# A change to a kernel

A Trainium2 kernel in raw Bass. Each change is traced through the code before it is run; then its result is given, and at the end why.

## The inputs

From the reference program:

~~~python
D_MODEL = 1024
BATCH = 1
SEQ = 512
DEPTH = 1
HG_HEADS = 8
HG_DK = 128
HG_DV = D_MODEL // HG_HEADS
HG_CHUNK = 64
RET_HEADS = 8
RET_DV = D_MODEL // RET_HEADS
RET_DK = RET_DV // 2
RET_CHUNK = 128
ROPE_BASE = 10000.0
EPS = 1e-6
HG_Q = HG_HEADS * HG_DK
HG_V = HG_HEADS * HG_DV
RET_Q = RET_HEADS * RET_DK
RET_V = RET_HEADS * RET_DV
SPLITS = [HG_Q, HG_Q, HG_V, HG_V, RET_Q, RET_Q, RET_V, RET_V, D_MODEL, D_MODEL]
D_IN = sum(SPLITS)
DEPTH_2 = 2
N_A_LAYERS = DEPTH_2 // 2
N_B_LAYERS = DEPTH_2 - N_A_LAYERS
CONV_WIDTH = 31
HEAD_DIM = 64
N_HEADS = D_MODEL // HEAD_DIM
N_KV_HEADS = N_HEADS // 4
GROUP = N_HEADS // N_KV_HEADS
WINDOW = 128
BLOCK = 128
N_BUCKETS = 32
MAX_DISTANCE = 128
D_FF = -(-8 * D_MODEL // (3 * 256)) * 256
NEG_INF = -1e30
_drawn_inputs = setup_inputs
def setup_inputs(seed=0):
    out = dict(first_inputs(seed))
    for name, value in second_inputs(seed + 1).items():
        if name != "x":
            out[name + "_2"] = value
    return out
def setup_inputs(seed=0):
    import zlib
    import numpy as np
    out = dict(_drawn_inputs(seed))
    spreads = {}
    factors = {'norm_g': 3.268,
     'b_ada': 3.12,
     'hg_lb_logits': 7.003,
     'hg_norm_g': 8.0,
     'ret_norm_g': 8.0,
     'conv_b_pw1_2': 3.627,
     'conv_ln_b_2': 3.868,
     'norm_kv_2': 4.274,
     'sinks_2': 8.0}
    for name, (base, spread) in spreads.items():
        noise = np.random.default_rng([zlib.crc32(name.encode()), seed]).standard_normal(out[name].shape)
        drawn = base * np.exp(spread * noise) if base else spread * noise
        out[name] = __import__('jax').numpy.asarray(drawn.astype(out[name].dtype))
    for name, factor in factors.items():
        out[name] = (out[name] * factor).astype(out[name].dtype)
    return out
~~~

## The kernel

This version passes the check below. Parts that the changes do not touch are left out, as marked.

~~~python
from contextlib import ExitStack
import numpy as np
import concourse.bass as bass
from concourse import mybir
F32 = mybir.dt.float32
F32R = mybir.dt.float32r
I32 = mybir.dt.int32
ACT = mybir.ActivationFunctionType
ALU = mybir.AluOpType
AX_X = mybir.AxisListType.X
P = 128
T = 512
D = 1024
KC = D // P
NT = T // P
SLOTS = 4
# ... lines 17 to 19 left out
LEVELS = 7
# ... lines 21 to 23 left out
TAPS = 31
PAD = TAPS - 1
FF_CHUNKS = 22
FF_PARTS = (8, 8, 6)
AH = 16
KVH = 4
HD = 64
BAND = 256
# ... lines 32 to 44 stand in the diff
def tap_schedule():
    stop = {c: SHARED_AT if c == SHARED_CHUNK else TAPS for c in DVE_CHUNKS}
    done, bank, last, order, runs, n = {c: 0 for c in DVE_CHUNKS}, {}, {}, [], [], 0
    free = list(TAP_BANKS)
    for upto in range(1, KC + 1):
        left = sum(stop[c] - done[c] for c in DVE_CHUNKS)
        run = []
        for _ in range(TAP_RUNS[upto - 1] if upto < KC else left):
            new = [c for c in DVE_CHUNKS if c < upto and c not in bank and c not in order]
# ... lines 54 to 60 left out
            n += 1
            if done[c] == stop[c]:
                free.append(bank.pop(c))
                order.append(c)
# ... lines 65 to 72 stand in the diff
def phase_starts():
    sizes = [("pairs", PAIRS * PAIR_CHUNKS), ("w_out", KC), ("pw1", 2 * KC), ("pw2", KC)]
    for layer in range(2):
        if layer == 1:
# ... lines 77 to 79 left out
    at, starts = 0, {}
# ... lines 81 to 85 left out
START, QUADS = phase_starts()
VEC = {}
_at = 0
for _name, _n in (("norm_g", KC), ("b_ada", 3 * KC), ("lb0", KC), ("lb1", KC), ("hg_norm_g", KC),
                  ("ret_norm_g", KC), ("norm_mix", 2 * KC), ("norm_ffn", 2 * KC), ("b_pw1", 2 * KC),
                  ("w_dw", TAPS * KC), ("b_dw", KC), ("ln_g", KC), ("ln_b", KC), ("b_pw2", KC),
                  ("norm_kv", KC), ("norm_final", KC), ("final_g", KC), ("c", KC)):
    VEC[_name] = _at
# ... lines 94 to 101 left out
class Steps:
    def __init__(self, eng, sem):
        self.eng, self.sem = eng, sem
        self.base, self.local, self.i, self.per = 0, 0, None, 0
    def enter(self, i, per):
        self.base, self.local, self.i, self.per = self.base + self.local, 0, i, per
    def leave(self, trips):
        assert self.local == self.per, (self.local, self.per)
        self.base, self.local, self.i, self.per = self.base + trips * self.per, 0, None, 0
# ... lines 111 to 113 left out
        return self.local
    def wait(self, local=None):
        v = self.base + (self.local if local is None else local)
        self.eng.wait_ge(self.sem, v if self.i is None else self.i * self.per + v)
# ... lines 118 to 124 stand in the diff
        def sb(name, shape, dt=F32, where=ctx):
            return where.enter_context(nc.sbuf_tensor(name, shape, dt))
        def sem(name):
            return ctx.enter_context(nc.semaphore(name))
# ... lines 129 to 142 stand in the diff
        ident = sb("ident", [P, P])
        eps_col = sb("eps_col", [P, 1])
        mod = sb("mod", [P, 3 * KC])
        conv_gain = sb("conv_gain", [P, KC])
# ... lines 147 to 150 left out
        hbuf = sb("hbuf", [P, 4, T])
        sink = sb("sink", [P, AH])
        sink_neg = sb("sink_neg", [P, AH])
# ... lines 154 to 158 left out
        first = ExitStack()
# ... lines 160 to 171 left out
        c_wide = sb("c_wide", [P, 2, D], where=ada_mem)
        ada_mem.close()
        mixed = sb("mixed", [P, KC, T], where=first)
        packed = sb("packed", [P, 2, LEVELS, T // 2], where=first)
# ... lines 176 to 184 left out
        unit = sb("unit", [P, 2, T], where=first)
        at_near = sb("at_near", [P, T], where=first)
        at_far = sb("at_far", [P, 6 * P], where=first)
        at_r = sb("at_r", [P, 2, 10 * P], where=first)
# ... lines 189 to 213 stand in the diff
        kT = sb("kT", [P, 2, T], where=attn_mem)
        vtok = sb("vtok", [P, NT, KVH * HD], where=attn_mem)
        qT = sb("qT", [P, 2, T], where=attn_mem)
        scores = sb("scores", [P, 2, NT, BAND], where=attn_mem)
        pT = sb("pT", [P, 2, 2 * NT - 1, P], where=attn_mem)
        attn_mem.close()
        end_mem = ExitStack()
        y = sb("y", [P, KC, T], where=end_mem)
        end_mem.close()
        second.close()
        gps = ctx.enter_context(nc.psum_tensor("gps", [P, SLOTS, T], F32))
        aps = ctx.enter_context(nc.psum_tensor("aps", [P, 4, T], F32))
        shift_at = [aps[:, 1, 0:P], aps[:, 2, 0:P], aps[:, 3, 0:P], gps[:, 3, 0:P]]
        raw_in = [sem(f"raw_in{j}") for j in range(SLOTS)]
        hi_ready = [sem(f"hi_ready{j}") for j in range(SLOTS)]
        lo_ready = [sem(f"lo_ready{j}") for j in range(SLOTS)]
        tile_done = [sem(f"tile_done{j}") for j in range(SLOTS)]
        evicted = [sem(f"evicted{j}") for j in range(SLOTS)]
# ... lines 232 to 236 left out
        tap_added = sem("tap_added")
# ... lines 238 to 245 left out
        hot_in_sem = sem("hot_in_sem")
# ... lines 247 to 277 left out
        m_lo = sem("m_lo")
        rel_full = sem("rel_full")
        rel_copied = sem("rel_copied")
        rel_out = sem("rel_out")
# ... lines 282 to 292 stand in the diff
        conv_sum = sem("conv_sum")
        mean_done = sem("mean_done")
        center_done = sem("center_done")
        s_full = sem("s_full")
# ... lines 297 to 310 left out
        def vcol(name, c=0):
            return vec[:, VEC[name] + c:VEC[name] + c + 1]
# ... lines 313 to 325 left out
        def close(ap, level):
            return ap.rearrange("p (n e h) -> p n e h", e=2, h=(P >> level) // 2)
# ... lines 328 to 346 left out
        def _(sp):
            def load(I, j):
                sp.dma_start(w_raw[:, j, :], weights[bass.ds(I * SLOTS + j, 1)].rearrange("a p c -> p (a c)"))\
                  .then_inc(raw_in[j], 16)
            for c in range(2):
                k = slice(c * KC // 2, (c + 1) * KC // 2)
                sp.dma_start(x0[:, k, :], x_turned.rearrange("(k p) t -> p k t", p=P)[:, k, :]).then_inc(x_in[c], 16)
            for c in range(KC):
                sp.dma_start(ada_w[:, 2 * c:2 * c + 2, :], ada_in[2 * c:2 * c + 2].rearrange("c p k -> p c k"))\
                  .then_inc(ada_loaded[c], 16)
                if c in (2, 4, 6):
                    load(0, c // 2 - 1)
            load(0, 3)
            sp.dma_start(ident[:], ident_in).then_inc(consts_in, 16)
            sp.dma_start(lvl_mask[:], lvl_in.rearrange("p (l c) -> p l c", l=LEVELS)).then_inc(consts_in, 16)
# ... lines 362 to 368 stand in the diff
            for c in range(KC):
                sp.wait_ge(y_ready, c + 1)
                sp.dma_start(outT[c * P:(c + 1) * P, :], y[:, c, :]).then_inc(out_done, 16)
            sp.wait_ge(out_done, 16 * KC)
        @block.gpsimd
        def _(pool):
            TT = nc.gpsimd.tensor_tensor
            for j in range(SLOTS):
                pool.sem_inc(lo_ready[j], 1)
            def w_low(I, j):
                pool.wait_ge(hi_ready[j], I + 1)
                TT(w_lo[:, j, :], w_raw[:, j, :], w_hi[:, j, :].bitcast(F32), ALU.subtract).then_inc(lo_ready[j], 1)
            for c in range(3):
                w_low(0, c)
            with pool.Fori(0, PAIRS) as p:
# ... lines 384 to 386 left out
            for c in range(FIRST_LOW):
                pool.wait_ge(m_hi, c + 1)
                TT(xa_lo[:, c, :], mixed[:, c, :], xa_hi[:, c, :].bitcast(F32), ALU.subtract).then_inc(m_lo, 1)
            w_low(START["w_out"], 3)
            with pool.Fori(START["w_out"] + 1, START["pw1"]) as i:
                for j in range(SLOTS):
# ... lines 393 to 402 stand in the diff
                if i > 1:
                    pool.wait_ge(tap_added, i - 1)
                if c == SHARED_CHUNK and k == SHARED_AT:
                    pool.wait_ge(conv_done, TAPS_END.index(c) + 1)
                TT(conv[:, c, :], conv[:, c, :], products[(i - 1) % len(products)], ALU.add).then_inc(tap_added, 1)
            def taps(first, last):
                for i in range(max(first, 1), last):
                    tap(i)
            pool.wait_ge(both_ready, 1)
            for n in range(3, 2 * KC):
# ... lines 413 to 426 stand in the diff
            TT(total, conv[:, DVE_CHUNKS[0], :], conv[:, POOL_CHUNK, :], ALU.add).then_inc(conv_sum, 1)
            taps(TAPS, len(POOL_TAPS))
            w_low(START["pw2"], 2)
            w_low(START["pw2"], 3)
            with pool.Fori(START["pw2"] + 1, QUADS) as i:
# ... lines 432 to 434 left out
        def _(act):
            own = Steps(act, act_own)
            def w_high(I, j):
                act.wait_ge(raw_in[j], I * 16 + 16)
                act.wait_ge(tile_done[j], I + 1)
                nc.scalar.copy(w_hi[:, j, :], w_raw[:, j, :]).then_inc(hi_ready[j], 1)
            def ahead(I, j):
                if not isinstance(I, int) or I * SLOTS + j + 3 < QUADS * SLOTS:
# ... lines 443 to 448 left out
            def rms_square(n, c, src):
                if c >= 2:
                    act.wait_ge(sum_done, SUMS[n] - KC + c - 1)
                nc.scalar.activation(sq[:, c % 2, :], src, ACT.Square).then_inc(sq_ready, 1)
# ... lines 453 to 456 left out
            def gain_high(dst, c, gain):
                nc.scalar.mul(dst[:, c, :], res[:, c, :], gain(c)).then_inc(xh_ready, 1)
            act.dma_start(vec[:], vec_in).then_inc(vec_loaded, 16)
            act.dma_start(c_wide[:, 0, :], c_in.to_broadcast([P, D])).then_inc(c_loaded, 16)
            nc.scalar.preload_act_table(ACT.Sigmoid)
            act.wait_ge(vec_loaded, 16)
            nc.scalar.activation(c_col[:, 1, :], vec[:, VEC["c"]:VEC["c"] + KC], ACT.Sigmoid).then_inc(c_sig, 1)
# ... lines 464 to 475 left out
            for c in range(KC):
# ... lines 477 to 482 left out
                nc.scalar.activation(xa_hi[:, c, :], hbuf[:, c % 4, :], ACT.Identity, bias=mod[:, c:c + 1]).then_inc(xh_ready, 1)
            with act.Fori(0, PAIRS) as p:
# ... lines 485 to 492 left out
                def decays(e):
# ... lines 494 to 496 left out
                    nc.scalar.activation(hbuf[:, 1, :], cum[:, e, :], ACT.Exp).then_inc(decay_ready, 1)
                def far_scores(e):
                    u = U_LV[e] + 5
                    nc.scalar.copy(at_far[:, 0:3 * P], bank(u)[:, 0:3 * P]).then_inc(taken[u % 4], 1)
                    nc.scalar.copy(at_far[:, 3 * P:], bank(u + 1)[:, 0:3 * P]).then_inc(taken[(u + 1) % 4], 1)
                def head_square(e, r):
                    nc.scalar.activation(hbuf[:, 2 + r, :], bank(U_AV[e][r]), ACT.Square).then_inc(osq_ready, 1)
# ... lines 504 to 515 left out
                for e in range(2):
                    nc.scalar.activation(forget[:, e, :], chunk(e), ACT.Sigmoid).then_inc(evicted[e], 1)
# ... lines 518 to 524 left out
                act.dma_start(gates[:], ret_tab[bass.ds(p, 1)].rearrange("a p n t -> p (a n) t")).then_inc(tabs_in, 16)
                ahead(at(4), 0)
                decays(0)
                def values(c, r):
                    full(at(c + 1), (c + 1) % SLOTS)
                    act.sem_inc(tile_done[c % SLOTS], 1)
                    for n in range(2):
                        b = gps[:, (c + n) % SLOTS, :]
                        nc.scalar.copy(val[:, 2 * n:2 * n + 2, r, :], b.rearrange("p (t v) -> p t v", t=2))\
                          .then_inc(evicted[(c + n) % SLOTS], 1)
                values(4, 0)
                for n in range(2):
                    b = full(at(6 + n), 2 + n)
                    ahead(at(7 + n), (7 + n) % SLOTS)
                    nc.scalar.copy(rqk[:, n, :], b).then_inc(evicted[2 + n], 1)
                    act.wait_ge(evicted[2 + n], at(6 + n) + 2)
# ... lines 541 to 550 left out
                def gate_product(c, e, first):
# ... lines 552 to 557 left out
                    else:
                        act.wait_ge(evicted[(c - 2) % SLOTS], at(c - 2) + 2)
                        nc.scalar.activation(sq[:, e, :], b, ACT.Sigmoid).then_inc(evicted[c % SLOTS], 1)
# ... lines 561 to 579 left out
            act.dma_start(res[:], xT.rearrange("(k p) t -> p k t", p=P)).then_inc(res_in, 16)
            for c in range(KC):
                if c in (0, KC - 1):
                    act.wait_ge(mixed_ready, 2 * PAIRS + (0 if c == 0 else 1))
# ... lines 584 to 591 stand in the diff
                    if c >= first_ahead:
                        ahead(START[phase] + c // SLOTS, c % SLOTS)
                    act.wait_ge(evicted[c % SLOTS], START[phase] + c // SLOTS + 2)
                    if gain is not None:
# ... lines 596 to 599 left out
                    if double is not None:
                        square = nc.scalar.activation(hbuf[:, c % 2, :], res[:, c, :], ACT.Square, scale=double(c))
                    square.then_inc(sq_ready, 1)
            residual("w_out", RMS_FIRST, lambda c: conv_gain[:, c:c + 1], xb_hi, lambda c: vcol("final_g", c))
            act.wait_ge(sum_done, SUMS[RMS_FIRST])
            own.done(nc.scalar.activation(lnv[:], aps[:, 0, :], ACT.Ln, bias=eps_col[:], scale=1.0 / D))
            nc.scalar.activation(rstd[:], lnv[:], ACT.Exp, scale=-0.5)
            nc.scalar.activation(sq[:, 0, :], lnv[:], ACT.Exp, scale=-1.0).then_inc(rstd_ready, 1)
            act.wait_ge(double_ready, 1)
            act.wait_ge(rstd_ready, RMS_FIRST + 1)
            own.done(nc.scalar.activation(lnv[:], sq[:, 1, :], ACT.Ln, bias=eps_col[:], scale=1.0 / D))
# ... lines 611 to 626 stand in the diff
                    src, w = glu[:, c, k:k + T], vcol("w_dw", c + k * KC)
                    if k == 0 or k == SHARED_AT and c == SHARED_CHUNK:
                        act.wait_ge(evicted[2 * (c % 2)], START["pw1"] + c // 2 + 2)
                    if k == 0:
                        nc.scalar.activation(conv[:, c, :], src, ACT.Identity, bias=vcol("b_dw", c), scale=w).then_inc(product, 1)
                    else:
# ... lines 633 to 661 stand in the diff
            def conv_out(m):
# ... lines 663 to 678 stand in the diff
                rms_square(RMS_LN, c, conv[:, c, :])
            rms_finish(RMS_LN, lnv)
            for c in range(KC):
                act.wait_ge(h_ready, KC + c + 1)
                nc.scalar.activation(conv[:, c, :], hbuf[:, c % 4, :], ACT.Silu, bias=vcol("ln_b", c))
                nc.scalar.activation(xa_hi[:, c, :], hbuf[:, c % 4, :], ACT.Silu, bias=vcol("ln_b", c))\
                  .then_inc(xh_ready, 1)
            ffn_gain = lambda layer: lambda c: vcol("norm_ffn", layer * KC + c)
            residual("pw2", RMS_FF0, ffn_gain(0), xb_hi, first_ahead=1)
            rms_finish(RMS_FF0)
            def ffn(layer, hidden, n_next, gain=None, dst=None):
                for part, n in enumerate(FF_PARTS):
                    f0 = layer * FF_CHUNKS + sum(FF_PARTS[:part])
                    with act.Fori(0, n // 2) as i:
                        I = i + START[f"up{layer}{part}"]
                        for m in range(2):
                            ahead(I, 2 * m)
                            act.wait_ge(evicted[2 * m], I + 2)
# ... lines 697 to 699 left out
                            nc.scalar.copy(hidden[:, bass.ds(i * 2 + m, 1), :], hbuf[:, 2 * m:2 * m + 1, :]).then_inc(ff_hi, 1)
# ... lines 701 to 706 left out
            I = START["kv"]
# ... lines 708 to 719 left out
            for t in range(NT):
                ins = nc.scalar.mul(vtok[:, t, :], gps[:, 2 + t // 2, (t % 2) * 2 * P:(t % 2 + 1) * 2 * P], r_col[:, 1, t:t + 1])
                if t % 2:
                    ins.then_inc(evicted[2 + t // 2], 1)
# ... lines 724 to 730 left out
            def attention_high(c):
                act.wait_ge(o_full, c + 1)
                nc.scalar.copy(xb_hi[:, c, :], gps[:, c % SLOTS, :]).then_inc(o_hi, 1)
# ... lines 734 to 757 left out
        def _(dve):
            own = Steps(dve, dve_own)
            TT, TS, STT = nc.vector.tensor_tensor, nc.vector.tensor_scalar, nc.vector.scalar_tensor_tensor
# ... lines 761 to 764 left out
            for j in range(SLOTS):
                dve.sem_inc(evicted[j], 1)
# ... lines 767 to 770 left out
            def x_build(src, gain, hi, lo):
                dve.wait_ge(rstd_ready, RMS_LN + 1)
                def h(c):
                    STT(hbuf[:, c % 4, :], src[:, c, :], gain(c), lnv[:], ALU.mult, ALU.mult).then_inc(h_ready, 1)
                for c in range(3):
                    h(c)
                for c in range(KC):
                    dve.wait_ge(xh_ready, KC * X_PW2 + c + 1)
                    TT(lo[:, c, :], src[:, c, :], hi[:, c, :].bitcast(F32), ALU.subtract).then_inc(x_ready, 1)
                    if c + 3 < KC:
                        h(c + 3)
            def gain_low(b, c, gain, hi, lo):
                dve.wait_ge(xh_ready, KC * b + c + 1)
                STT(lo[:, c, :], res[:, c, :], gain(c), hi[:, c, :].bitcast(F32), ALU.mult, ALU.subtract).then_inc(x_ready, 1)
# ... lines 785 to 793 left out
            TT(lbt[:, 1, :], l1, lbt[:, 2, :], ALU.subtract).then_inc(lb_shift, 1)
# ... lines 795 to 797 left out
            TT(c_col[:, 0, :], vec[:, VEC["c"]:VEC["c"] + KC], c_col[:, 1, :], ALU.mult).then_inc(c_col_ready, 1)
# ... lines 799 to 808 left out
            def scaled_input(c):
# ... lines 810 to 814 left out
                STT(hbuf[:, c % 4, :], x0[:, c, :], mix_gain[:, c:c + 1], rstd[:], ALU.mult, ALU.mult).then_inc(h_ready, 1)
# ... lines 816 to 834 left out
            with dve.Fori(0, PAIRS) as p:
# ... lines 836 to 840 left out
                def was_evicted(c):
                    dve.wait_ge(evicted[c % SLOTS], at(c) + 2)
# ... lines 843 to 847 left out
                def exponents(e):
# ... lines 849 to 852 left out
                    TT(hbuf[:, 0, :].rearrange("p (e a s) -> p e a s", e=2, a=2), view(x, P - 1, [[P + 1, 2], [P, 2], [0, P]]),
                       x.rearrange("p (e a s) -> p e a s", e=2, a=2), ALU.subtract).then_inc(exps_ready, 1)
# ... lines 855 to 910 left out
                def z_gate(c, e, r, gain):
                    dve.wait_ge(gate_sig, p * 4 + (2 * r + e + 1))
                    STT(gates[:, 2 * r + e, :], gps[:, c % SLOTS, :], vdyn(gain, p * 2 + e), sq[:, e, :],
                        ALU.mult, ALU.mult).then_inc(evicted[c % SLOTS], 1)
# ... lines 915 to 925 left out
                for e in range(2):
                    dve.wait_ge(q_sig, p * 2 + (e + 1))
                    TT(q[:, e, :], gps[:, 2 + e, :], sq[:, e, :], ALU.mult).then_inc(evicted[2 + e], 1)
# ... lines 929 to 937 left out
                for e in range(2):
# ... lines 939 to 944 left out
                    dve.sem_inc(lo_ready[c % SLOTS], 1)
# ... lines 946 to 951 left out
                for e in range(2):
                    was_evicted(4 + e)
                    dve.sem_inc(evicted[e], 1)
                dve.wait_ge(tabs_in, p * 16 + 16)
                for n in range(2):
# ... lines 957 to 959 left out
                    TT(rqk[:, n, :], rqk[:, n, :], unit[:, n, :], ALU.add).then_inc(rot_ready, 1)
# ... lines 961 to 976 left out
                def mix(e):
# ... lines 978 to 981 left out
                    TT(out[:, :, :, 1, :], view(a, 3 * P - 1, back), view(b, 3 * P - 1, back), ALU.add).then_inc(mixed_ready, 1)
# ... lines 983 to 1004 left out
            for c in range(FIRST_LOW, KC):
                dve.wait_ge(m_hi, c + 1)
                dve.wait_ge(mixed_ready, 2 * PAIRS + 1)
# ... lines 1008 to 1016 stand in the diff
            def residual(phase, n, scale=None, shift=None, build=None, double=False):
                def add_squares(m):
                    dve.wait_ge(sq_ready, KC * n + m + 1)
                    if m > 1:
                        dve.wait_ge(sq_used, USED[n] + m - 1)
                    ins = TT(lnv[:], sq[:, 0, :] if m == 1 else lnv[:], sq[:, m % 2, :], ALU.add)
                    if double:
                        total = hbuf[:, 2, :]
                        ins = TT(total, hbuf[:, 0, :] if m == 1 else total, hbuf[:, m % 2, :], ALU.add)
                    ins.then_inc(sq_used, 1)
                for c in range(KC):
                    I, j = START[phase] + c // SLOTS, c % SLOTS
                    b = full(I, j)
                    if scale is not None:
                        ins = STT(res[:, c, :], b, scale(c), res[:, c, :], ALU.mult, ALU.add)
                    elif shift is not None:
                        ins = STT(res[:, c, :], b, shift(c), res[:, c, :], ALU.add, ALU.add)
                    else:
                        ins = TT(res[:, c, :], b, res[:, c, :], ALU.add)
                    ins.then_inc(evicted[j], 1)
# ... lines 1037 to 1040 left out
                if build is not None:
                    dve.wait_ge(evicted[SLOTS - 1], START[phase] + KC // SLOTS + 1)
# ... lines 1043 to 1046 left out
            TS(rel_rows[:], aps[0:AH, 3, 0:REACH + 1], -1.0, None, ALU.mult).then_inc(rel_copied, 1)
# ... lines 1048 to 1052 left out
            def normed_residual(c):
                STT(res[:, c, :], res[:, c, :], vcol("final_g", c), rstd[:], ALU.mult, ALU.mult).then_inc(res_ready, 1)
            made_at = {}
            def taps(plan):
                for c, k, b, last in plan:
                    src, w, bank = glu[:, c, k:k + T], vcol("w_dw", c + k * KC), aps[:, b, :]
                    if k == 0:
                        dve.wait_ge(evicted[2 * (c % 2)], START["pw1"] + c // 2 + 2)
                        before = [n for n, d in enumerate(TAPS_END) if bank_of[d] == b and n < TAPS_END.index(c)]
                        if before:
                            dve.wait_ge(conv_done, before[-1] + 1)
                        made_at[c] = own.mark(TS(bank, src, w, vcol("b_dw", c), ALU.mult, ALU.add))
                    else:
                        own.wait(made_at[c])
                        if not last:
                            made_at[c] = own.mark(STT(bank, src, w, bank, ALU.mult, ALU.add))
                        else:
                            STT(conv[:, c, :], src, w, bank, ALU.mult, ALU.add).then_inc(conv_done, 1)
            bank_of = {c: b for run in TAP_PLAN for c, _, b, _ in run}
            def halves_in(c):
                I, j = START["pw1"] + c // 2, 2 * (c % 2)
                TT(conv[:, c, :], full(I, j + 1), lnv[:], ALU.mult).then_inc(evicted[j + 1], 1)
                own.mark(TT(gps[:, j, :], full(I, j), lnv[:], ALU.mult))
                return I, j
# ... lines 1077 to 1083 stand in the diff
                    taps(TAP_PLAN[c - 1][:-2])
                I, j = halves_in(c)
                scaled_at = own.local
                if c > 0:
                    taps(TAP_PLAN[c - 1][-2:])
                gate(c, I, j, scaled_at)
            taps(TAP_PLAN[KC - 1])
            dve.wait_ge(mean_done, 1)
            for c in range(KC):
                STT(conv[:, c, :], aps[:, 1, :], -1.0 / D, conv[:, c, :], ALU.mult, ALU.add).then_inc(center_done, 1)
# ... lines 1094 to 1097 left out
            x_build(conv, lambda c: vcol("ln_g", c), xa_hi, xa_lo)
# ... lines 1099 to 1102 left out
            def ffn(layer, hidden_hi, hidden_lo, norm, n_next, build=None):
                dve.wait_ge(rstd_ready, norm + 1)
                for part, n in enumerate(FF_PARTS):
                    f0 = layer * FF_CHUNKS + sum(FF_PARTS[:part])
                    with dve.Fori(0, n // 2) as i:
                        I = i + START[f"up{layer}{part}"]
                        for m in range(2):
                            h = hbuf[:, 2 * m, :]
                            dve.wait_ge(ff_lo, i * 2 + (f0 + m + 1))
                            TT(sq[:, m, :], full(I, 2 * m), rstd[:], ALU.mult).then_inc(evicted[2 * m], 1)
                            TT(h, full(I, 2 * m + 1), rstd[:], ALU.mult).then_inc(evicted[2 * m + 1], 1)
                            dve.wait_ge(silu_ready, i * 2 + (f0 + m + 1))
                            dve.wait_ge(evicted[2 * m + 1], I + 2)
                            TT(h, h, sq[:, m, :], ALU.mult).then_inc(ff_ready, 1)
                            dve.wait_ge(ff_hi, i * 2 + (f0 + m + 1))
                            TT(hidden_lo[:, bass.ds(i * 2 + m, 1), :], hbuf[:, 2 * m:2 * m + 1, :],
                               hidden_hi[:, bass.ds(i * 2 + m, 1), :].bitcast(F32), ALU.subtract).then_inc(ff_lo, 1)
                    if part < len(FF_PARTS) - 1:
                        with dve.Fori(0, KC // SLOTS) as i:
                            for j in range(SLOTS):
                                r = res[:, bass.ds(i * SLOTS + j, 1), :]
                                full(i + START[f"down{layer}{part}"], j)
                                TT(r, gps[:, j:j + 1, :], r, ALU.add).then_inc(evicted[j], 1)
# ... lines 1126 to 1130 left out
            for j in range(2):
                TT(kT[:, j, :], full(START["kv"], j), rstd[:], ALU.mult).then_inc(evicted[j], 1)
            TS(sink_neg[:], sink[:], -1.0, None, ALU.mult)
            dve.wait_ge(bias_in, 16)
            def queries(c):
                STT(qT[:, c % 2, :], full(START["q"] + c // SLOTS, c % SLOTS), -HD ** -0.5, rstd[:], ALU.mult, ALU.mult)\
                    .then_inc(evicted[c % SLOTS], 1)
# ... lines 1138 to 1157 left out
            def attention_low(c):
                dve.wait_ge(o_hi, c + 1)
                TT(xb_lo[:, c, :], gps[:, c % SLOTS, :], xb_hi[:, c, :].bitcast(F32), ALU.subtract).then_inc(o_lo, 1)
# ... lines 1161 to 1174 left out
            for c in range(KC):
                STT(y[:, c, :], res[:, c, :], vcol("norm_final", c), rstd[:], ALU.mult, ALU.mult).then_inc(y_ready, 1)
        @block.tensor
        def _(pe):
            mm = nc.tensor.matmul
            for j in range(SLOTS):
                pe.sem_inc(tile_done[j], 1)
            def ready(I, j):
                pe.wait_ge(lo_ready[j], I + 2)
                pe.wait_ge(evicted[j], I + 1)
# ... lines 1185 to 1236 left out
            def sum_squares(n, c):
                pe.wait_ge(sq_ready, KC * n + c + 1)
                mm(aps[:, 0, :], ones[:], sq[:, c % 2, :], start=c == 0, stop=c == KC - 1).then_inc(sum_done, 1)
# ... lines 1240 to 1284 left out
            def pair(p):
# ... lines 1286 to 1338 left out
                def attend(e, r):
# ... lines 1340 to 1347 left out
                    for n in range(2):
                        c = (4, 10)[r] + n
                        pe.wait_ge(evicted[c % SLOTS], at(c) + 2)
                    def values(j):
                        return val[:, TURNED[j], r, e * P:(e + 1) * P]
                    if r == 0:
# ... lines 1354 to 1356 left out
                        for j, (n0, n1) in enumerate(((0, 3), (3, 5), (5, 6))):
                            src = at_far[:, n0 * P:n1 * P]
                            if j == 1:
                                src = src.rearrange("p (x s) -> p x s", x=2)
                            last = mm(later(b, j + 1), values(j), src, start=False, stop=j == 2)
                    else:
                        for j in range(NT):
                            o, n = CAUSAL[j]
                            src = at_r[:, e, o:o + n]
                            if j == 2:
                                src = src.rearrange("p (x s) -> p x s", x=2)
                            last = mm(later(b, j), values(j), src, start=j == 0, stop=j == NT - 1)
                    last.then_inc(bank_full[u % 4], 1)
                def head_sum(e, r):
                    u = U_NORM[e][r]
                    pe.wait_ge(osq_ready, p * 4 + (2 * e + r + 1))
                    mm(bank(u), ones[:], hbuf[:, 2 + r, :], start=True, stop=True).then_inc(bank_full[u % 4], 1)
# ... lines 1374 to 1383 left out
                for c in GATE_CHUNKS:
                    pe.wait_ge(evicted[c % SLOTS], at(c - 4) + 2)
# ... lines 1386 to 1417 left out
            def layer_then(phase, quads, x, operand, between):
                I = START[phase]
# ... lines 1420 to 1423 left out
                with pe.Fori(1, quads) as i:
# ... lines 1425 to 1427 left out
            layer("w_out", xa, first=1)
            pe.wait_ge(hot_in_sem, 32)
            pe.wait_ge(rel_copied, 1)
            mm(aps[0:AH, 3, 0:REACH + 1], rel[:], hot[:], start=True, stop=True).then_inc(rel_full, 1)
# ... lines 1432 to 1463 stand in the diff
            layer("pw2", xa, first=SLOTS)
            def ffn(layer_n, b, norm, x, hidden):
                for part, n in enumerate(FF_PARTS):
                    f0 = layer_n * FF_CHUNKS + sum(FF_PARTS[:part])
# ... lines 1468 to 1470 left out
                    else:
                        with pe.Fori(0, n // 2) as i:
# ... lines 1473 to 1476 left out
                    if part < len(FF_PARTS) - 1:
                        with pe.Fori(0, KC // SLOTS) as i:
# ... lines 1479 to 1483 left out
            I = START["kv"]
# ... lines 1485 to 1489 left out
            def band_scores(c):
                pe.wait_ge(evicted[c % SLOTS], START["q"] + c // SLOTS + 2)
# ... lines 1492 to 1571 left out
def weight_stream(w_ada, w_in, w_out, pw1, pw2, w_kv, w_q, w_o, up, down):
# ... lines 1573 to 1579 left out
    hq, hf, hi, hz = 0, KC, 2 * KC, 3 * KC
# ... lines 1581 to 1590 left out
    for c in range(KC):
        out += [cols(pw1, c), cols(pw1, KC + c)]
    out += [cols(pw2, c) for c in range(KC)]
    heads = head_order()
    for layer in range(2):
        if layer == 1:
            out += [cols(w_kv, c) for c in range(4)]
            wq = w_q.reshape(D, AH, HD)[:, heads].reshape(D, D)
            wo = w_o.reshape(AH, HD, D)[heads].reshape(D, D)
# ... lines 1600 to 1604 left out
            out += [cols(down[layer][f * P:(f + n) * P], c) for c in range(KC)]
            f += n
    assert len(out) == QUADS * SLOTS
    return np.stack([chunk(w) for w in out])
# ... lines 1609 to 1614 stand in the diff
def shape_constants():
    lin = np.linspace(0.0, 1.0, RET_DK // 2, dtype=np.float32)
    inv = (np.float32(1.0) / np.power(np.float32(10000.0), lin)).astype(np.float32)
    ang = (np.arange(T, dtype=np.float32)[:, None] * inv[None, :]).astype(np.float32)
    cos, sin = (np.tile(f(ang.astype(np.float64)).T, (2, 1)) for f in (np.cos, np.sin))
    sin[:ROT_HALF] *= -1.0
    tab = np.zeros((PAIRS, P, 4, T))
    t = np.arange(T)
    for h in range(HEADS):
        rows = slice((h % 2) * RET_DK, (h % 2 + 1) * RET_DK)
# ... lines 1625 to 1628 left out
    lvl = np.zeros((P, LEVELS, T // 2), np.int32)
    for level in range(LEVELS):
        size, h = P >> level, (P >> level) // 2
        mask = np.zeros((P, 2 * P // size, 2, h), np.int32)
# ... lines 1633 to 1641 left out
    hot = np.zeros((33, REACH + 1), np.float32)
# ... lines 1643 to 1653 left out
def kernel(**inputs):
    import concourse.bacc as bacc
    from concourse.bass_utils import run_bass_kernel_spmd
    a = {k: np.asarray(v) for k, v in inputs.items()}
    columns = {
        "norm_g": a["norm_g"], "b_ada": a["b_ada"], "lb0": a["hg_lb_logits"][0], "lb1": a["hg_lb_logits"][1],
        "hg_norm_g": a["hg_norm_g"], "ret_norm_g": a["ret_norm_g"], "norm_mix": a["norm_mix_2"],
        "norm_ffn": a["norm_ffn_2"], "b_pw1": a["conv_b_pw1_2"], "w_dw": a["conv_w_dw_2"], "b_dw": a["conv_b_dw_2"],
# ... lines 1662 to 1665 left out
    arrays = {
        "weights": weight_stream(a["w_ada"][0], a["w_in"][0], a["w_out"][0], a["conv_w_pw1_2"][0], a["conv_w_pw2_2"][0],
                                 a["w_kv_2"], a["w_q_2"][0], a["w_o_2"][0], a["ffn_w_up_2"], a["ffn_w_down_2"]),
        "ada_in": ada_chunks(a["w_ada"][0]),
        "c_in": np.ascontiguousarray(a["c"].reshape(1, D)),
        "xT": np.ascontiguousarray(a["x"][0].T),
# ... lines 1672 to 1677 stand in the diff
    nc = bacc.Bacc("TRN2", target_bir_lowering=False, num_devices=1)
    aps = {k: nc.dram_tensor(f"{k}_dram", v.shape, mybir.dt.from_np(v.dtype), kind="ExternalInput").ap()
           for k, v in arrays.items()}
    scratch = nc.dram_tensor("rel_scratch_dram", (AH, P, REACH + 1), F32, kind="Internal").ap()
    outT = nc.dram_tensor("outT_dram", (D, T), F32, kind="ExternalOutput").ap()
    program(nc, rel_scratch=scratch, outT=outT, **aps)
    r = run_bass_kernel_spmd(nc, [{f"{k}_dram": v for k, v in arrays.items()}], core_ids=[0])
    return np.ascontiguousarray(np.asarray(r.results[0]["outT_dram"]).T)[None]
~~~

## The check

Each version is built for the chip and then run in the instruction-level simulator with its race detector on. The run must end, and the outputs must be finite and agree with the reference within bounds. A version can fail by a data race, a semaphore race, a deadlock, NaN or inf, wrong values, a read of memory that it has not written, or a refusal by the build. The simulator fills memory that was never written with NaN and refuses most reads of bytes that still belong to an earlier tile. The race detector takes semaphore waits and drains, with what follows from them, as order. Queue order serves between TensorE's matmuls and transposes, except in the row-tile case below; on another engine it does not order a compute instruction's write after an earlier compute instruction's read, whatever the distance. It also counts as data races, when nothing orders them, two engines on one PSUM bank and 32-partition quadrant, reads included; two matmuls from different row tiles of one tiling mode into one bank and quadrant; and two Pool instructions in which different Q7 cores both read or both write the same 16 partitions, the cores being counted from each operand's start partition. A wait on an engine's compute instruction covers its earlier compute instructions. Most reads of SBUF or PSUM bytes last written under another tensor's name are refused, padding included.

## Change 1, to the kernel above

~~~diff
--- before.py
+++ after.py
@@ -32,13 +32,13 @@
 REACH = 383
 NEG = -1e30
 ADA_CHUNKS = 2 * KC
-DVE_CHUNKS = (0, 2, 3, 4, 5)
+DVE_CHUNKS = (0, 2, 3, 4)
 POOL_CHUNK = 1
 SHARED_CHUNK = 2
-SHARED_AT = 20
-PE_FIRST = 6
+SHARED_AT = 25
+PE_FIRST = 5
 PE_CONV = KC - PE_FIRST
-POOL_TAPS_FROM = 10
+POOL_TAPS_FROM = 6
 POOL_TAPS = [(POOL_CHUNK, k) for k in range(TAPS)] + [(SHARED_CHUNK, k) for k in range(SHARED_AT, TAPS)]
 TAP_BANKS = (0, 2, 3)
 TAP_RUNS = (8, 10, 12, 12, 12, 12, 12)
@@ -65,8 +65,11 @@
         runs.append(run)
     return runs, order
 TAP_PLAN, TAPS_END = tap_schedule()
-TAP_GROUP = 8
-TAP_GROUPS = -(-TAPS // TAP_GROUP)
+FOLD = 4
+TAP_SETS = -(-TAPS // FOLD)
+GROUP = P // FOLD
+SPREAD = (TAP_SETS - 1) * FOLD + T
+GLU = PAD + T + 2
 XB_PAD = 224
 PAIR_CHUNKS = 20
 GATE_CHUNKS = (8, 9)
@@ -118,7 +121,7 @@
     def done(self, ins):
         self.mark(ins)
         self.wait()
-def program(nc, weights, ada_in, c_in, xT, x_turned, vec_in, sinks_in, rel_in, ret_tab, lvl_in, eye_in, tri_in, hot_in, ident_in,
+def program(nc, weights, ada_in, c_in, xT, x_turned, vec_in, sinks_in, rel_in, ret_tab, lvl_in, eye_in, tri_in, hot_in, ident_in, taps_in,
             rel_scratch, outT):
     ctx = ExitStack()
     with ctx:
@@ -129,14 +132,13 @@
         w_raw = sb("w_raw", [P, SLOTS, D])
         w_hi = sb("w_hi", [P, SLOTS, D], F32R)
         w_lo = sb("w_lo", [P, SLOTS, D], F32R)
-        xa_mem = ExitStack()
-        diag_hi = sb("diag_hi", [P, TAP_GROUPS * TAP_GROUP, P], F32R, where=xa_mem)
-        low_mem = ExitStack()
-        diag_lo = sb("diag_lo", [P, TAP_GROUPS * TAP_GROUP, P], F32R, where=low_mem)
-        low_mem.close()
-        x0 = sb("x0", [P, KC, T], where=xa_mem)
-        xa_mem.close()
+        spread_mem = ExitStack()
+        spread = sb("spread", [P, PE_CONV, FOLD, SPREAD], where=spread_mem)
+        spread_mem.close()
         xa_hi = sb("xa_hi", [P, KC, T], F32R)
+        x0_mem = ExitStack()
+        x0 = sb("x0", [P, KC, T], where=x0_mem)
+        x0_mem.close()
         xa_lo = sb("xa_lo", [P, KC, T], F32R)
         vec = sb("vec", [P, VECS])
         ones = sb("ones", [P, P])
@@ -189,25 +191,19 @@
         first.close()
         second = ExitStack()
         sb("line_up", [P, XB_PAD], where=second)
-        turn_mem = ExitStack()
-        turn_hi = sb("turn_hi", [P, TAP_GROUPS * TAP_GROUP, P], F32R, where=turn_mem)
-        turn_lo = sb("turn_lo", [P, TAP_GROUPS * TAP_GROUP, P], F32R, where=turn_mem)
-        turn_mem.close()
         xb_hi = sb("xb_hi", [P, KC, T], F32R, where=second)
         xb_lo = sb("xb_lo", [P, KC, T], F32R, where=second)
         res = sb("res", [P, KC, T], where=second)
+        pack_mem = ExitStack()
+        packs = sb("packs", [P, PE_CONV, FOLD * TAP_SETS, GROUP], where=pack_mem)
+        pack_mem.close()
         bias = sb("bias", [P, AH, BAND], where=second)
         conv_mem = ExitStack()
-        glu = sb("glu", [P, KC, PAD + T], where=conv_mem)
-        early_mem = ExitStack()
-        hot = sb("hot", [33, REACH + 1], where=early_mem)
-        rel = sb("rel", [33, AH], where=early_mem)
-        rel_rows = sb("rel_rows", [AH, REACH + 1], where=early_mem)
-        early_mem.close()
-        glu_hi = sb("glu_hi", [P, 2, PAD + T], F32R, where=conv_mem)
-        glu_lo = sb("glu_lo", [P, 2, PAD + T], F32R, where=conv_mem)
-        tap_hi = sb("tap_hi", [P, TAP_GROUPS * TAP_GROUP, PE_CONV], F32R, where=conv_mem)
-        tap_lo = sb("tap_lo", [P, TAP_GROUPS * TAP_GROUP, PE_CONV], F32R, where=conv_mem)
+        glu = sb("glu", [P, KC, GLU], where=conv_mem)
+        tap_table = sb("tap_table", [P, PE_CONV * FOLD * TAP_SETS + GROUP], where=conv_mem)
+        hot = sb("hot", [33, REACH + 1], where=conv_mem)
+        rel = sb("rel", [33, AH], where=conv_mem)
+        rel_rows = sb("rel_rows", [AH, REACH + 1], where=conv_mem)
         conv = sb("conv", [P, KC, T], where=conv_mem)
         conv_mem.close()
         attn_mem = ExitStack()
@@ -282,11 +278,9 @@
         bias_in = sem("bias_in")
         res_ready = sem("res_ready")
         sig_ready = sem("sig_ready")
-        glu_high = sem("glu_high")
-        glu_low = sem("glu_low")
-        taps_high = sem("taps_high")
-        taps_ready = sem("taps_ready")
-        diag_ready = sem("diag_ready")
+        taps_loaded = sem("taps_loaded")
+        pack_ready = sem("pack_ready")
+        spread_in = [sem(f"spread_in{m}") for m in range(PE_CONV)]
         conv_full = sem("conv_full")
         conv_copied = sem("conv_copied")
         conv_done = sem("conv_done")
@@ -362,7 +356,25 @@
             sp.dma_start(eye_mask[:], eye_in).then_inc(consts_in, 16)
             sp.dma_start(tri[:], tri_in).then_inc(consts_in, 16)
             sp.dma_start(sink[:], sinks_in.to_broadcast([P, AH])).then_inc(consts_in, 16)
-            with sp.Fori(1, QUADS) as i:
+            with sp.Fori(1, START["pw2"]) as i:
+                for j in range(SLOTS):
+                    sp.wait_ge(lo_ready[j], i + 1)
+                    load(i, j)
+            def spread_out(m):
+                c = PE_FIRST + m
+                sp.wait_ge(evicted[2 * (c % 2)], START["pw1"] + c // 2 + 2)
+                for g in range(FOLD):
+                    for s in range(FOLD):
+                        sp.dma_start(spread[s * GROUP:(s + 1) * GROUP, m, g, :], glu[g * GROUP:(g + 1) * GROUP, c, s:s + SPREAD])\
+                          .then_inc(spread_in[m], 16)
+            for j in range(SLOTS):
+                sp.wait_ge(lo_ready[j], START["pw2"] + 1)
+                load(START["pw2"], j)
+                if j == 2:
+                    spread_out(0)
+            for m in range(1, PE_CONV):
+                spread_out(m)
+            with sp.Fori(START["pw2"] + 1, QUADS) as i:
                 for j in range(SLOTS):
                     sp.wait_ge(lo_ready[j], i + 1)
                     load(i, j)
@@ -393,10 +405,6 @@
                     w_low(i, j)
             for j in range(3):
                 w_low(START["pw1"], j)
-            def low(m):
-                pool.wait_ge(glu_high, m + 1)
-                TT(glu_lo[:, m % 2, :], glu[:, PE_FIRST + m, :], glu_hi[:, m % 2, :].bitcast(F32), ALU.subtract)\
-                    .then_inc(glu_low, 1)
             def tap(i):
                 c, k = POOL_TAPS[i]
                 pool.wait_ge(product, i + 1)
@@ -413,14 +421,12 @@
                 w_low(START["pw1"] + n // SLOTS, n % SLOTS)
                 if n >= POOL_TAPS_FROM:
                     taps(2 * (n - POOL_TAPS_FROM), 2 * (n - POOL_TAPS_FROM) + 2)
-            low(0)
             at = 2 * (2 * KC - POOL_TAPS_FROM)
-            taps(at, at + 6)
-            low(1)
+            taps(at, at + 3)
             w_low(START["pw2"], 0)
-            taps(at + 6, at + 12)
+            taps(at + 3, at + 6)
             w_low(START["pw2"], 1)
-            taps(at + 12, TAPS)
+            taps(at + 6, TAPS)
             total = hbuf[:, 3, :]
             pool.wait_ge(tap_added, TAPS - 1)
             pool.wait_ge(conv_done, TAPS_END.index(DVE_CHUNKS[0]) + 1)
@@ -584,8 +590,7 @@
                 nc.scalar.copy(xa_hi[:, c, :], mixed[:, c, :]).then_inc(m_hi, 1)
             act.dma_start(hot[:], hot_in).then_inc(hot_in_sem, 16)
             act.dma_start(rel[0:32, :], rel_in).then_inc(hot_in_sem, 16)
-            taps = vec[:, VEC["w_dw"]:VEC["w_dw"] + TAP_GROUPS * TAP_GROUP * KC].rearrange("p (k c) -> p k c", c=KC)
-            nc.scalar.copy(tap_hi[:], taps[:, :, PE_FIRST:]).then_inc(taps_high, 1)
+            act.dma_start(tap_table[:], taps_in).then_inc(taps_loaded, 16)
             def residual(phase, n, gain=None, dst=None, double=None, first_ahead=0):
                 tables()
                 for c in range(KC):
@@ -611,16 +616,6 @@
             nc.scalar.activation(sq[:, 0, :], lnv[:], ACT.Exp, scale=-0.5).then_inc(second_ready, 1)
             act.wait_ge(rel_copied, 2)
             act.dma_start(rel_scratch, rel_rows[:, None, :].to_broadcast([AH, P, REACH + 1])).then_inc(rel_out, 16)
-            def diagonal(m, k):
-                hi, lo = ((diag_hi, diag_lo), (turn_hi, turn_lo))[m % 2]
-                nc.scalar.mul(hi[:, k, :], ident[:], tap_hi[:, k, m:m + 1].bitcast(F32))
-                last = nc.scalar.mul(lo[:, k, :], ident[:], tap_lo[:, k, m:m + 1].bitcast(F32))
-                if k % TAP_GROUP == TAP_GROUP - 1 or k == TAPS - 1:
-                    last.then_inc(diag_ready, 1)
-            def diagonals(m, groups):
-                for g in groups:
-                    for k in range(g * TAP_GROUP, min((g + 1) * TAP_GROUP, TAPS)):
-                        diagonal(m, k)
             def tap_products(first, last):
                 for i in range(max(first, 0), max(last, 0)):
                     c, k = POOL_TAPS[i]
@@ -633,29 +628,15 @@
                         if i > len(products):
                             act.wait_ge(tap_added, i - len(products))
                         nc.scalar.mul(products[(i - 1) % len(products)], src, w).then_inc(product, 1)
-            def split_high(m):
-                c = PE_FIRST + m
-                act.wait_ge(evicted[2 * (c % 2)], START["pw1"] + c // 2 + 2)
-                nc.scalar.copy(glu_hi[:, m % 2, :], glu[:, c, :]).then_inc(glu_high, 1)
             nc.scalar.preload_act_table(ACT.Sigmoid)
-            act.wait_ge(taps_ready, 1)
             for c in range(KC):
                 I, j = START["pw1"] + c // 2, 2 * (c % 2)
                 ahead(I, j)
-                if c < TAP_GROUPS:
-                    diagonals(0, (c,))
                 ahead(I, j + 1)
-                if c > PE_FIRST:
-                    split_high(c - PE_FIRST - 1)
-                tap_products(4 * c - 14, 4 * c - 12)
+                tap_products(4 * c + 6 - 2 * POOL_TAPS_FROM, 4 * c + 8 - 2 * POOL_TAPS_FROM)
                 act.wait_ge(evicted[j + 1], I + 2)
                 nc.scalar.activation(conv[:, c, :], conv[:, c, :], ACT.Sigmoid, bias=vcol("b_pw1", c + KC)).then_inc(sig_ready, 1)
-                if c == PE_FIRST:
-                    act.wait_ge(rel_out, 16)
-                    band = bass.AP(rel_scratch.tensor, P - 1, [[REACH, P], [P * (REACH + 1), AH], [1, BAND]])
-                    act.dma_start(bias[:], band).then_inc(bias_in, 16)
-                tap_products(4 * c - 12, 4 * c - 10)
-            split_high(PE_CONV - 1)
+                tap_products(4 * c + 8 - 2 * POOL_TAPS_FROM, 4 * c + 10 - 2 * POOL_TAPS_FROM)
             for j in range(SLOTS):
                 act.wait_ge(evicted[j], START["pw2"] + 1)
             ahead(START["pw2"], 0)
@@ -663,16 +644,13 @@
                 act.wait_ge(conv_full, m + 1)
                 nc.scalar.activation(conv[:, PE_FIRST + m, :], gps[:, m, :], ACT.Identity, bias=vcol("b_dw", PE_FIRST + m))\
                   .then_inc(conv_copied, 1)
-            at = 4 * KC - 14
-            for k in range(TAPS):
-                diagonal(1, k)
-                if k % 4 == 3:
-                    tap_products(at, at + 3)
-                    at += 3
-                if k == 3 * TAP_GROUP - 1:
-                    conv_out(0)
+            at = 4 * KC + 6 - 2 * POOL_TAPS_FROM
             tap_products(at, len(POOL_TAPS))
-            conv_out(1)
+            for m in range(PE_CONV):
+                conv_out(m)
+            act.wait_ge(rel_out, 16)
+            band = bass.AP(rel_scratch.tensor, P - 1, [[REACH, P], [P * (REACH + 1), AH], [1, BAND]])
+            act.dma_start(bias[:], band).then_inc(bias_in, 16)
             tables()
             for c in range(KC):
                 act.wait_ge(center_done, c + 1)
@@ -1008,9 +986,13 @@
                 TT(xa_lo[:, c, :], mixed[:, c, :], xa_hi[:, c, :].bitcast(F32), ALU.subtract).then_inc(m_lo, 1)
             nc.vector.memset(rel[32:33, :], NEG).then_inc(rel_copied, 1)
             nc.vector.memset(glu[:, :, 0:PAD], 0.0)
-            taps = vec[:, VEC["w_dw"]:VEC["w_dw"] + TAP_GROUPS * TAP_GROUP * KC].rearrange("p (k c) -> p k c", c=KC)
-            dve.wait_ge(taps_high, 1)
-            TT(tap_lo[:], taps[:, :, PE_FIRST:], tap_hi[:].bitcast(F32), ALU.subtract).then_inc(taps_ready, 1)
+            nc.vector.memset(glu[:, :, PAD + T:], 0.0)
+            dve.wait_ge(taps_loaded, 16)
+            n = FOLD * TAP_SETS
+            mask = tap_table[:, None, PE_CONV * n:].to_broadcast([P, n, GROUP])
+            for m in range(PE_CONV):
+                TT(packs[:, m], tap_table[:, m * n:(m + 1) * n, None].to_broadcast([P, n, GROUP]), mask, ALU.mult)\
+                    .then_inc(pack_ready, 1)
             dve.wait_ge(res_in, 16)
             for j in range(2):
                 dve.wait_ge(evicted[2 + j], START["w_out"] + 1)
@@ -1077,7 +1059,7 @@
             def gate(c, I, j, scaled_at):
                 dve.wait_ge(sig_ready, c + 1)
                 own.wait(scaled_at)
-                STT(glu[:, c, PAD:], gps[:, j, :], vcol("b_pw1", c), conv[:, c, :], ALU.add, ALU.mult).then_inc(evicted[j], 1)
+                STT(glu[:, c, PAD:PAD + T], gps[:, j, :], vcol("b_pw1", c), conv[:, c, :], ALU.add, ALU.mult).then_inc(evicted[j], 1)
             dve.wait_ge(both_ready, 1)
             for c in range(KC):
                 if c > 0:
@@ -1432,32 +1414,32 @@
             layer_then("pw1", KC // 2, xb, x_wait(X_CONV_IN), lambda: sum_running(RMS_FIRST, double=True))
             def add_to_mean(src, first=False, last=False):
                 return mm(aps[:, 1, :], ones[:], src, start=first, stop=last)
+            def packed_taps(m):
+                pe.wait_ge(pack_ready, m + 1)
+                pe.wait_ge(evicted[m], START["pw2"] + 1)
+                pe.wait_ge(spread_in[m], 16 * FOLD * FOLD)
+                for q in range(TAP_SETS):
+                    for g in range(FOLD):
+                        last = mm(gps[g * GROUP:(g + 1) * GROUP, m, :], packs[:, m, g * TAP_SETS + q, :],
+                                  spread[:, m, g, q * FOLD:q * FOLD + T], start=q == 0, stop=q == TAP_SETS - 1)
+                last.then_inc(conv_full, 1)
             for m in range(PE_CONV):
-                pe.wait_ge(glu_low, m + 1)
-                pe.wait_ge(evicted[m], START["pw2"] + 1)
-                hi, lo = ((diag_hi, diag_lo), (turn_hi, turn_lo))[m % 2]
-                for k in range(TAPS):
-                    if k % TAP_GROUP == 0:
-                        pe.wait_ge(diag_ready, m * TAP_GROUPS + k // TAP_GROUP + 1)
-                    out, src = gps[:, m, :], slice(k, k + T)
-                    mm(out, hi[:, k, :], glu_hi[:, m % 2, src], start=k == 0, stop=False)
-                    mm(out, hi[:, k, :], glu_lo[:, m % 2, src], start=False, stop=False)
-                    last = mm(out, lo[:, k, :], glu_hi[:, m % 2, src], start=False, stop=k == TAPS - 1)
-                    if m == PE_CONV - 1 and k == 3 * TAP_GROUP:
-                        pe.wait_ge(conv_sum, 1)
-                        add_to_mean(hbuf[:, 3, :], first=True)
-                        pe.wait_ge(conv_done, TAPS_END.index(DVE_CHUNKS[2]) + 1)
-                        add_to_mean(conv[:, DVE_CHUNKS[2], :])
-                        pe.wait_ge(conv_copied, 1)
-                        add_to_mean(conv[:, PE_FIRST, :])
-                last.then_inc(conv_full, 1)
+                packed_taps(m)
+                if m == 1:
+                    pe.wait_ge(conv_sum, 1)
+                    add_to_mean(hbuf[:, 3, :], first=True)
+                    pe.wait_ge(conv_copied, 1)
+                    add_to_mean(conv[:, PE_FIRST, :])
+            pe.wait_ge(conv_copied, 2)
+            add_to_mean(conv[:, PE_FIRST + 1, :])
+            pe.wait_ge(conv_copied, PE_CONV)
+            add_to_mean(conv[:, KC - 1, :])
+            pe.wait_ge(tap_added, len(POOL_TAPS) - 1)
+            add_to_mean(conv[:, SHARED_CHUNK, :])
             for c in TAPS_END[-2:]:
                 pe.wait_ge(conv_done, TAPS_END.index(c) + 1)
-                add_to_mean(conv[:, c, :])
-            pe.wait_ge(tap_added, len(POOL_TAPS) - 1)
-            add_to_mean(conv[:, SHARED_CHUNK, :])
-            pe.wait_ge(conv_copied, PE_CONV)
-            add_to_mean(conv[:, KC - 1, :], last=True).then_inc(mean_done, 1)
+                last = add_to_mean(conv[:, c, :], last=c == TAPS_END[-1])
+            last.then_inc(mean_done, 1)
             for c in range(KC):
                 sum_squares(RMS_LN, c)
             dense_abreast(START["pw2"], xa, lambda k: pe.wait_ge(xh_ready, KC * X_PW2 + k + 1), x_wait(X_PW2))
@@ -1609,6 +1591,12 @@
 def ada_chunks(w_ada):
     return np.stack([m for c in range(KC) for m in (np.ascontiguousarray(w_ada[:, (KC + c) * P:(KC + c + 1) * P].T),
                                                     chunk(w_ada[:, c * P:(c + 1) * P]))])
+def tap_sets(w_dw):
+    taps = np.zeros((FOLD * TAP_SETS, D), np.float32)
+    taps[:TAPS] = w_dw
+    taps = taps[:, PE_FIRST * P:].reshape(TAP_SETS, FOLD, PE_CONV, FOLD, GROUP)
+    packed = taps.transpose(1, 4, 2, 3, 0).reshape(P, PE_CONV * FOLD * TAP_SETS)
+    return np.concatenate([packed, np.tile(np.eye(GROUP, dtype=np.float32), (FOLD, 1))], 1)
 def token_order():
     tiles = np.arange(T).reshape(NT, P)
     return np.concatenate([tiles[0], tiles[2], tiles[1][::-1], tiles[3][::-1]])
@@ -1672,6 +1660,7 @@
         "x_turned": np.ascontiguousarray(a["x"][0].T[:, token_order()]),
         "vec_in": np.ascontiguousarray(np.concatenate([columns[n].reshape(-1) for n in VEC]).reshape(VECS, P).T),
         "sinks_in": np.ascontiguousarray(a["sinks_2"].reshape(1, AH)[:, heads]),
+        "taps_in": np.ascontiguousarray(tap_sets(a["conv_w_dw_2"].reshape(TAPS, D))),
         "rel_in": np.ascontiguousarray(a["rel_bias_2"][:, heads]),
     }
     arrays |= {f"{k}_in" if k != "ret_tab" else k: v for k, v in shape_constants().items()}
~~~

### Trace

1. Hunks in order.
 - Constants: DVE chunks (0,2,3,4), SHARED_AT 25, PE_FIRST 5, PE_CONV 3, POOL_TAPS_FROM 6.
 - FOLD 4, TAP_SETS 8, GROUP 32, SPREAD 540, GLU 544.
 - SBUF: `spread` lies under `xa_hi`/`xa_lo`, `packs` under `bias`. `glu` widens, `tap_table` is new, the hi/lo and diagonal buffers go, and `hot`, `rel`, `rel_rows`, `conv` move.
 - Semaphores: `taps_loaded`, `pack_ready`, `spread_in[3]` replace five old ones.
 - SP: the weight loop splits around 48 `spread` DMAs.
 - Pool: `low` goes and tap counts change.
 - ACT: splits and diagonals go, `tap_table` is loaded, the `bias` DMA moves after `conv_out`.
 - DVE: tail memset, three products into `packs`, gate bound.
 - PE: column-tiled fp32 taps in gps 0..2, mean sum reordered.
 - Host: `tap_sets`, `taps_in`.

2. Do the indices give the convolution? `tap_sets` reshapes to (q,s,m,g,p) and transposes to (s,p,m,g,q). Row s*32+p, column m*32+g*8+q therefore holds tap 4q+s of channel (5+m)*128+g*32+p. The DMA puts glu[g*32+p, c, s+x] in spread[s*32+p, m, g, x]. The matmul reads x=4q+t, so the source is glu column 4q+s+t. First: q=0, s=0 gives column t. Middle: q=4, s=2 gives 18+t, tap 18. Last: q=7, s=3 gives 31+t with zero weight, up to column 542. The mask has 1 where row mod 32 equals the output column, so four shifts sum to output g*32+p. Values agree.

3. Are all bytes written and in bounds? `s:s+SPREAD` ends at 543 of 544. `glu[:, :, PAD + T:]` zeroes 542 and 543, the gate writes 30..541, and 0..29 are zeroed. The matmul ends at 28+512=540, all filled by DMA. `packs[:, m]` is [P,32,32], as are both broadcast inputs. A NaN times the zero tap does not occur, because those columns hold finite data.

4. Is the matmul form legal? lhsT is [128,32], rhs [128,512], output partitions 0, 32, 64 or 96 in one bank. The Trainium skill's TensorE page accepts output starts at 0/32/64/96 as column tiles. Four groups are open at once in one bank. `start=q == 0` clears written bits per bank and quadrant, as the PSUM page states, so quadrant g=1 does not disturb g=0. All use the same full row span, so the different-row-tile collision does not arise.

5. Is `spread` ordered? SP waits `evicted[2 * (c % 2)]`. For c=5: evicted[2] at START+4, reached by the gate of c=5 in quad START+2. For c=6: evicted[0] at START+5. For c=7: evicted[2] at START+5. The gate is the later writer of glu, and the memsets precede it on DVE, so the wait covers them. Memory: 3*4*540=6480 floats lie over the 8192 of xa. Their last PE readers are in w_out, before the pw1 results that DVE gated. PE waits `16 * FOLD * FOLD`=256, which is exactly 16 DMAs of 16: the full count, so no partial-completion case.

6. Who overwrites `spread` next? ACT writes `xa_hi` by Silu after `conv_out(2)`, which waits conv_full 3. DVE writes `xa_lo` after `xh_ready`. Both follow the PE reads.

7. Can `spread_out(0)`, standing before `load(START["pw2"], 3)`, deadlock? ACT's c=6 and c=7 `ahead` calls, by the +3 seen in its test, reach pw1 chunk 15 and pw2 chunks 0, 1, 2. Their loads precede the DMA wait. Only `ahead(START["pw2"], 0)` needs chunk 3, after the loop. Gate 5 needs none of these. `lo_ready[2]` at pw2+1 is w_low of n=14, whose high part ACT makes at c=5. No cycle.

8. Do Pool and ACT taps keep pace? ACT makes products up to 4c-4 before its sigmoid and 4c-2 after: 0 and 1 at c=1, up to 25 at c=7. Product 0 needs the gate of chunk 1, whose sigmoid is issued earlier. Pool takes taps 0,1 after n=6 and 18,19 after n=15, then at=20: 20..22, 23..25, 26..30, then 31..36. For chunk n=2c+1, Pool must have passed taps below 4c-10, and products below 4c-4 exist. The ring wait `tap_added, i - len(products)` is served, since Pool can run to chunk 2c+4 by then. After the loop ACT issues products 26..36 before `conv_out(0)`. Pool's total waits tap_added 30 and conv_done only, neither of which needs PE's conv output.

9. Is the mean complete? `total` carries chunks 0 and 1, then 5, 6, 7, then 2, then `TAPS_END[-2:]`. That must be {3,4}. The picking lines of `tap_schedule` are left out. Chunk 0 begins alone with 18 taps, chunk 2 needs only 25 and begins before 3, and 4 needs a freed bank since three exist. An even rotation gives roughly 22, 16 and 9 taps for 2, 3, 4 after run 7, so 2 finishes first. Nothing printed points to another order. Waits 1, 2 and PE_CONV on conv_copied match the chunks read.

10. `packs` against `bias`: 3072 floats under 4096. The bias DMA follows conv_full 3, so after the last PE read. It also waits rel_out 16. `pack_ready` m+1 precedes each read. Before that, the bytes belong to `first`. DVE has waited m_hi for chunks from FIRST_LOW on, and mixed_ready 2*PAIRS+1, so the attention readers on PE and ACT's copies are past. Pool may still read early `mixed` chunks; whether those lie under `packs` depends on left-out allocations. This stays a residual risk, not a finding.

11. The moved small buffers: `tap_table` is written by ACT's DMA and read by DVE after taps_loaded 16. `hot`, `rel` and `rel_rows` are disjoint from `conv`. The conv_mem sum drops from 10728 to 9360 floats. PE's mean uses aps bank 1, and DVE taps use 0, 2, 3. ACT reads gps bank m only after conv_full m+1, while PE has moved to another bank.

12. Weighing: indices, counts, quadrant clearing and the SP order all close. The riskiest new access is the DMA into `spread` over xa, closed by `sp.wait_ge(evicted[2 * (c % 2)], START["pw1"] + c // 2 + 2)` and PE's wait for 256. The remaining doubts are the hidden layout under `packs` and the hidden tap order; a race would be the first alternative. The forecast is a pass.

Verdict before the run: it passes the check (chance of passing: 79 in 100).

### Result

The version passed the check. It also gave the right result on a Trainium2 chip.

## Why change 1 passed

A near version failed with a data race:

~~~text
RaceCondition: Single-core race (core 0)
WRITE(tap_table) without proper synchronization with prior op WRITE(hot) that updates hot_in_sem to 16, but this WRITE only waited on hot_in_sem >= 0. Both are SDMA packets (numbered per (queue, engine) ring, over the whole run, in the order their producers registered them): prior is packets on HWDGE queue of Activation (qActDynamicHW) engines 0,1,2,3,4,5,6,7,8,9,10 (#7 on engine 0); current is packets on HWDGE queue of Activation (qActDynamicHW) engines 0,1,2,3,4,5,6,7,8,9,10,11,12,13,14,15 (#9 on engine 0): the two DMAs spray these bytes over their engines differently (or the simulator does  [cut]
[cut]
~~~

From that version to this one:

~~~diff
--- before.py
+++ after.py
@@ -201,10 +201,8 @@
         conv_mem = ExitStack()
         glu = sb("glu", [P, KC, GLU], where=conv_mem)
-        early_mem = ExitStack()
-        hot = sb("hot", [33, REACH + 1], where=early_mem)
-        rel = sb("rel", [33, AH], where=early_mem)
-        rel_rows = sb("rel_rows", [AH, REACH + 1], where=early_mem)
-        early_mem.close()
         tap_table = sb("tap_table", [P, PE_CONV * FOLD * TAP_SETS + GROUP], where=conv_mem)
+        hot = sb("hot", [33, REACH + 1], where=conv_mem)
+        rel = sb("rel", [33, AH], where=conv_mem)
+        rel_rows = sb("rel_rows", [AH, REACH + 1], where=conv_mem)
         conv = sb("conv", [P, KC, T], where=conv_mem)
         conv_mem.close()
~~~

The change most easily breaks at the new load of `tap_table`. ACT issues `act.dma_start(hot[:], hot_in)`, then the `rel` load, then `act.dma_start(tap_table[:], taps_in)`, with no wait between them.

In the near version `early_mem.close()` returned the bytes of `hot` before `tap_table` was allocated. Both then began right after `glu`. `tap_table` is 3·4·8+32 = 128 floats wide, so it covered the first 128 of the 384 columns of `hot` on 33 partitions. The message names exactly this pair: WRITE(tap_table) waited only on `hot_in_sem >= 0` after WRITE(hot).

The deciding rule is on the DMA page: two DMAs through the same engine or queue are not ordered, and only the full completion count orders them. The engine lists fit its rule for k: 33 partitions give 11 engines, 128 give 16.

Here `hot`, `rel` and `rel_rows` come from `conv_mem` after `tap_table`, so all four stand side by side until `conv_mem.close()`, and their order no longer matters. DVE reads `tap_table` after `dve.wait_ge(taps_loaded, 16)`, and PE reads `hot` after `pe.wait_ge(hot_in_sem, 32)`. What the near version does on a chip is not run.

The trace in hindsight. The forecast was right, but no step compared `tap_table` with `hot`. Step 11 came nearest: it put the small buffers apart from `conv` and gave `tap_table` its wait for 16. Its sums, 10728 and 9360, recount correctly.

Step 8 is false where it says Pool "takes taps 0,1 after n=6": `range(max(first, 1), last)` gives tap 1 only, and ACT writes product 0 straight into `conv`.

Step 9 guessed an even rotation in left-out lines. Step 10 left the layout under `packs` open. The pass settles both for this build in the simulator. The column-tile, `spread` and deadlock reasoning in steps 2 to 7 recounts correctly.

To carry over. When a change adds a DMA load into a buffer whose allocation follows a closed stack, compare its bytes with every earlier DMA destination in that stack. Issue on the same queue does not order the two writes, so use separate bytes or a wait for the full completion count.
